# A change to a kernel

A Trainium2 kernel in Tile. Each change is traced through the code before it is run; then its result is given, and at the end why.

## The inputs

From the reference program:

~~~python
D_MODEL = 1024
BATCH = 1
SEQ = 128
DEPTH = 4
DEC_BATCH = 1
DEC_SEQ = 512
PAST_LEN = 128
GRID_W = 64
N_MIXERS = 4
N_REPEAT = DEPTH // N_MIXERS
HEAD_DIM = 64
N_HEADS = D_MODEL // HEAD_DIM
N_KV_HEADS = N_HEADS // 4
Q_BLOCK = 128
NA_WIN_ROWS = 8
NA_WIN_COLS = 16
NA_QCOLS = 16
NA_KCOLS = 32
SWA_WINDOW = 128
MLA_Q_LORA = 256
MLA_KV_LORA = 128
MLA_NOPE = 64
MLA_ROPE = 32
MLA_V = 64
FFN_HIDDEN = ((8 * D_MODEL + 3 * 256 - 1) // (3 * 256)) * 256
ROPE_THETA = 10000.0
EPS = 1e-6
NEG_INF = -1e30
kernel_name = 'hybrid_dit_prefix_context_step'
~~~

The reference program's inputs, by name, type and shape:

~~~text
x_prompt: float32 [1, 128, 1024]
x_sample: float32 [1, 512, 1024]
cache_na_k: float32 [1, 1, 128, 16, 64]
cache_na_v: float32 [1, 1, 128, 16, 64]
cache_swa_k: float32 [1, 1, 128, 4, 64]
cache_swa_v: float32 [1, 1, 128, 4, 64]
cache_mla_ckv: float32 [1, 1, 128, 128]
cache_mla_kpe: float32 [1, 1, 128, 32]
cache_gqa_k: float32 [1, 1, 128, 4, 64]
cache_gqa_v: float32 [1, 1, 128, 4, 64]
c: float32 [1, 1024]
c_ctx: float32 [1024]
norm1_g: float32 [4, 1024]
norm2_g: float32 [4, 1024]
w_mod: float32 [4, 1024, 6144]
b_mod: float32 [4, 6144]
na_w_qkv: float32 [1, 1024, 3072]
na_q_g: float32 [1, 64]
na_k_g: float32 [1, 64]
na_rpb: float32 [1, 16, 15, 31]
na_w_o: float32 [1, 1024, 1024]
swa_w_qkv: float32 [1, 1024, 1536]
swa_q_g: float32 [1, 64]
swa_k_g: float32 [1, 64]
swa_sink: float32 [1, 16]
swa_w_o: float32 [1, 1024, 1024]
mla_w_dq: float32 [1, 1024, 256]
mla_q_lora_g: float32 [1, 256]
mla_w_uq: float32 [1, 256, 1536]
mla_q_nope_g: float32 [1, 64]
mla_q_pe_g: float32 [1, 32]
mla_w_dkv: float32 [1, 1024, 160]
mla_kv_lora_g: float32 [1, 128]
mla_k_pe_g: float32 [1, 32]
mla_w_ukv: float32 [1, 128, 2048]
mla_k_nope_g: float32 [1, 64]
mla_w_o: float32 [1, 1024, 1024]
gqa_w_qkv: float32 [1, 1024, 1536]
gqa_q_g: float32 [1, 64]
gqa_k_g: float32 [1, 64]
gqa_w_o: float32 [1, 1024, 1024]
ffn_w_gate: float32 [4, 1024, 2816]
ffn_w_up: float32 [4, 1024, 2816]
ffn_w_down: float32 [4, 2816, 1024]
~~~

## The kernel

This version passes the check below. Parts that the changes do not touch are left out, as marked.

~~~python
import contextlib
import itertools
import numpy as np
import concourse.bass as bass
from concourse import mybir
F32 = mybir.dt.float32
F32R = mybir.dt.float32r
AF = mybir.ActivationFunctionType
ALU = mybir.AluOpType
AX = mybir.AxisListType
P = 128
D = 1024
ND = 8
NL = 512
NP = 128
T = 640
NTT = 5
DEPTH = 4
NH = 16
HD = 64
HID = 2816
NF = 22
EPS = 1e-6
NEG = -1e30
COLS = ((0, 320), (320, 640))
PERM64 = np.array([*range(0, 16), *range(32, 48), *range(16, 32), *range(48, 64)])
PERM32 = np.array([*range(0, 8), *range(16, 24), *range(8, 16), *range(24, 32)])
NAME = ("na", "swa", "mla", "gqa")
BLK = 512
SLOTS = 4
MORE = {"whi": 5, "wlo": 5, "sum": 4}
PAIRS = ((0, 3), (3, 6), (6, 9), (9, 11))
HALF = ND // 2
LAST, EDGE = 2, 2
MODW, BURST = 256, 4
LEADS = ((3, 2, 1), (3, 2, 1), None, (3.5, 2.25, 1))
AHEAD = 100
def _kp(w):
    n = w.shape[1]
    return w.reshape(-1, P, n).transpose(1, 0, 2)
def weight_plan():
    plan = []
    def add(key, k, n, fn):
        plan.append((key, k, n, fn))
    def head_cols(base, g, perm):
        return np.concatenate([base + (4 * g + i) * HD + perm for i in range(4)])
    def pick(name, cols):
        return lambda a: _kp(a[name][0])[:, :, cols]
    for L in range(DEPTH):
        if L == 2:
            def low(a):
                w = np.concatenate([a["mla_w_dq"][0], a["mla_w_dkv"][0]], axis=1)
                return _kp(w)[:, :, np.concatenate([np.arange(384), 384 + PERM32])]
# ... lines 54 to 60 left out
        else:
# ... lines 62 to 68 left out
            for g in range(4):
                if L or g:
                    add((L, "q", g), 8, 256, pick(name, head_cols(0, g, perm)))
                if L == 0 and g:
                    add((L, "k", g), 8, 256, pick(name, head_cols(1024, g, perm)))
                if L == 0:
                    add((L, "v", g), 8, 256, pick(name, 2048 + 256 * g + np.arange(256)))
        for d in range(ND):
            add((L, "wo", d), 8, P, pick(NAME[L] + "_w_o", np.arange(d * P, d * P + P)))
        for f in range(NF):
            for nm in ("gate", "up"):
                add((L, nm, f), 8, P,
                    lambda a, L=L, nm=nm, f=f: _kp(a["ffn_w_" + nm][L][:, f * P:(f + 1) * P]))
        for p, (i0, i1) in enumerate(PAIRS):
            for d in range(ND):
                rows = np.concatenate([np.arange(f * P, (f + 1) * P) for i in range(i0, i1) for f in (i, i + NF // 2)])
                add((L, "down", p, d), 2 * (i1 - i0), P,
                    lambda a, L=L, d=d, rows=rows: _kp(a["ffn_w_down"][L][rows, d * P:(d + 1) * P]))
    return plan
PLAN = weight_plan()
WIDX, NBLK = {}, 0
# ... lines 90 to 93 left out
COL = {"na_q": 0, "na_k": 1, "mla_qn": 2, "mla_kn": 3, "cq0": 4, "cq1": 5, "ckv": 6}
NCOL = 7
ROW_SPEC = [[("na_k_g", 64)],
# ... lines 97 to 100 left out
ROW, NROW = {}, [0]
# ... lines 102 to 106 left out
def rope_tables(half):
    quarter = half // 2
    inv = (np.float32(10000.0) ** (-np.arange(quarter, dtype=np.float32) / np.float32(quarter))).astype(np.float32)
    t = np.arange(NL)
    ang = np.concatenate([(t // 64).astype(np.float32)[:, None] * inv,
                          (t % 64).astype(np.float32)[:, None] * inv], axis=1)
    c = np.ones((T, half), np.float32)
    s = np.zeros((T, half), np.float32)
    c[:NL] = np.cos(ang)
    s[:NL] = np.sin(ang)
    tab = np.concatenate([c, c, -s, s], axis=1).astype(np.float32)
    return np.ascontiguousarray(tab.reshape(NTT, P, 4 * half).transpose(1, 0, 2))
# ... lines 119 to 132 left out
def swa_masks():
    q = np.arange(P)[:, None]
    k = np.arange(P)[None]
    left = np.where(k >= q, 0.0, NEG)
    right = np.where(k <= q, 0.0, NEG)
    z = np.zeros((P, P))
    return np.concatenate([z, left, z, right, z], axis=1).astype(np.float32)
def to_perm(a):
    return a.reshape(8, 8, 8, *a.shape[1:]).swapaxes(0, 1).reshape(a.shape)
def host_arrays(a):
# ... lines 143 to 152 left out
    def fm(x):
        return np.ascontiguousarray(x.T.reshape(ND, P, -1).transpose(1, 0, 2))
# ... lines 155 to 164 left out
    cols = [np.tile(a[n][0], 2) for n in ("na_q_g", "na_k_g", "mla_q_nope_g", "mla_k_nope_g")]
    cols += [a["mla_q_lora_g"][0, :P], a["mla_q_lora_g"][0, P:], a["mla_kv_lora_g"][0]]
    h["cols"] = np.ascontiguousarray(np.stack(cols, axis=1))
    for L in range(DEPTH):
# ... lines 169 to 189 left out
    def kdup(k, perm):
        kt = k[0, 0][:, :, perm].transpose(2, 1, 0)
        return np.ascontiguousarray(np.concatenate([kt, kt], axis=0))
# ... lines 193 to 202 left out
OUTS = {"y": (P, ND, T), "nk0": (P, 1024), "nv0": (P, 1024), "nk1": (P, 256), "nv1": (P, 256),
        "nckv": (P, 128), "nkpe": (P, 32), "nk3": (P, 256), "nv3": (P, 256)}
def host_results(r):
    y = r["y"].transpose(1, 0, 2).reshape(D, T).T
    inv64, inv32 = np.argsort(PERM64), np.argsort(PERM32)
    def heads(x, n, inv=None):
        x = x.reshape(P, n, HD)
        if inv is not None:
            x = x[:, :, inv]
        return np.ascontiguousarray(x[None, None])
    return (np.ascontiguousarray(y[NL:])[None], np.ascontiguousarray(y[:NL])[None],
            heads(r["nk0"], 16), heads(r["nv0"], 16), heads(r["nk1"], 4, inv64), heads(r["nv1"], 4),
            np.ascontiguousarray(r["nckv"][None, None]), np.ascontiguousarray(r["nkpe"][:, inv32][None, None]),
            heads(r["nk3"], 4, inv64), heads(r["nv3"], 4))
class Net:
    def __init__(self, nc, tc, a, o, depth=DEPTH):
        self.nc, self.tc, self.a, self.o, self.depth = nc, tc, a, o, depth
        self.flip, self.flop = 0, 0
        self.slots(None)
    def mm(self, out, lhsT, rhs, start, stop):
        self.nc.tensor.matmul(out, lhsT=lhsT, rhs=rhs, start=start, stop=stop, skip_group_check=True)
    def alt(self, out, in_, share=0.5):
        self.flip += share
        if self.flip >= 1:
            self.flip -= 1
            self.nc.scalar.copy(out, in_)
        else:
            self.nc.vector.tensor_copy(out, in_)
    def banks(self, kind):
        self.kind = {"ffn": {"big": (1, 6), "sm": (1, 2)}, "narrow": {"S": (1, 3), "tp": (1, 2), "sm": (1, 3)},
                     "wide": {"S": (2, 2), "tp": (1, 2), "sm": (1, 2)}}[kind]
        return self.tc.tile_pool(name=f"ps_{kind}", bufs=1, reuse_waits="tile", space=bass.MemoryType.PSUM)
    def ps(self, name="sm"):
        n, bufs = self.kind[name]
        return self.psum.tile([P, 512] if n == 1 else [P, 2, 512], F32, tag=name, name=name, bufs=bufs)
    def weights(self, key, part=None):
        i, k, n, per = WIDX[key]
        nc, out = self.nc, []
        for j, k0 in enumerate(range(0, k, per)):
            if part not in (None, j):
                continue
            w = (min(k0 + per, k) - k0) * n
            raw = self.slot("raw")
            nc.sync.dma_start(raw[:, :w], self.a["wall"][i + j, :, :w])
            self.flop += 0 if self.more else 1
            hi, lo = self.two(raw[:, :w], nc.gpsimd if self.flop >= 1 else nc.vector)
            self.flop -= self.flop >= 1
            out += [(hi[:, c:c + n], lo[:, c:c + n]) for c in range(0, w, n)]
        return out
    def two(self, raw, eng):
        hi, lo = (self.slot(n)[:, :raw.shape[1]] for n in ("whi", "wlo"))
        self.nc.scalar.copy(hi, raw)
        eng.tensor_tensor(lo, raw, hi.bitcast(F32), ALU.subtract)
        return hi, lo
    def slots(self, more):
        self.more = more
        self.free = {n: [f"{n}{i}" for i in range(SLOTS)] for n in ("raw", "whi", "wlo")}
        if more:
            for n, k in MORE.items():
                self.free[n] = self.free.get(n, []) + [f"{n}_{i}" for i in range(k)]
    def slot(self, name):
        tag = self.free[name].pop(0)
        self.free[name].append(tag)
        pool = self.more if "_" in tag else self.wp
        return pool.tile([P, BLK], F32 if name in ("raw", "sum") else F32R, tag=tag, name=name)
    def row(self, name):
        o, w = ROW[name]
        return self.rows[:, o:o + w]
    def load_rows(self, L, pool):
        self.rows = self.load("rows", [P, NROW[L]], self.a[f"rows{L}"], pool)
    def col(self, name):
        i = COL[name]
        return self.cols[:, i:i + 1]
    def run(self):
        nc, tc = self.nc, self.tc
        with tc.tile_pool(name="const", bufs=1, reuse_waits="tile") as self.cp, \
                tc.tile_pool(name="wp", bufs=1, reuse_waits="tile") as self.wp:
            self.constants()
            for L in range(self.depth):
                self.layer(L)
    def load(self, name, shape, src, pool=None, dt=F32):
        t = (pool or self.cp).tile(shape, dt, tag=name, name=name)
        self.nc.sync.dma_start(t, src)
        return t
    def constants(self):
        nc, a, cp = self.nc, self.a, self.cp
        cond = self.load("cond", [P, 2 * ND + 30], a["cond"])
        self.silu = nc.scalar.activation(cond, cond, AF.Silu)
        self.cond = cond
        self.x = cp.tile([P, ND, T], F32, tag="x", name="x")
        self.rstd = cp.tile([P, T], F32, tag="rstd", name="rstd")
        self.mods = {}
        self.mod_done = {}
        self.sq = {}
    def more_constants(self):
        nc, a, cp = self.nc, self.a, self.cp
        consts = self.load("consts", [P, 264], a["consts"])
        self.ident, self.ones, self.sel = consts[:, :P], consts[:, P:2 * P], consts[:, 2 * P:]
        self.bmod = self.load("bmod", [P, DEPTH, 48], a["bmod"])
        self.ng = self.load("ng", [P, DEPTH, 2, ND], a["ng"])
        self.cols = self.load("cols", [P, NCOL], a["cols"])
        self.eps = cp.tile([P, 1], F32, tag="eps", name="eps")
        nc.vector.memset(self.eps, EPS)
        nc.vector.tensor_scalar(self.col("na_q"), self.col("na_q"), HD ** -0.5, None, ALU.mult)
        nc.vector.scalar_tensor_tensor(self.col("mla_qn"), self.col("mla_qn"), 96 ** -0.5, self.col("mla_kn"),
                                       ALU.mult, ALU.mult)
    def mod_tiles(self, L):
        if L not in self.mods:
            self.mods[L] = (self.cp.tile([P, 48, 2], F32, tag="mod", name="mod", bufs=2),
                            self.cp.tile([P, 2, ND, 2], F32, tag="moda", name="moda", bufs=2))
        return self.mods[L]
    def mod_first(self, b, pool):
# ... lines 315 to 318 left out
        for k in range(ND):
            raw = pool.tile([P, 512], F32, tag="raw1", name="raw1", bufs=12)
# ... lines 321 to 323 left out
        ev = pool.tile([P, P], F32, tag="modev", name="modev", bufs=2)
# ... lines 325 to 327 left out
        def pick(x):
            return x.rearrange("p (s d) c -> p s d c", s=2)[:, :, 2 * b:2 * b + 2]
# ... lines 330 to 334 left out
    def mod_part(self, L, c0, pool):
# ... lines 336 to 347 left out
        ev = pool.tile([P, w], F32, tag="modev", name="modev")
# ... lines 349 to 351 left out
        for i in range(n):
            self.mm(tp[:, 8 * i:8 * i + 8], ev[:, i * P:(i + 1) * P], self.sel, True, True)
        for i in range(n):
            b = self.bmod[:, L, f0 + i:f0 + 4 * n:n].unsqueeze(2).to_broadcast([P, 4, 2])
            nc.vector.tensor_tensor(mod[:, f0 + i:f0 + 4 * n:n], tp[:, 8 * i:8 * i + 8].rearrange(
                "p (j c) -> p j c", j=4), b, ALU.add)
        for m, at in ((0, 8), (1, 32)):
            lo, hi = max(at, f0), min(at + ND, f0 + 4 * n)
            if lo < hi:
                g = self.ng[:, L, m, lo - at:hi - at].unsqueeze(2).to_broadcast([P, hi - lo, 2])
                nc.vector.scalar_tensor_tensor(moda[:, m, lo - at:hi - at], mod[:, lo:hi], 1.0, g, ALU.add, ALU.mult)
        yield
    def mod_load(self, pool):
        if self.mod_todo:
            L, c, k0 = self.mod_todo.pop(0)
            raws = []
            for k in range(k0, k0 + BURST):
                raws.append(pool.tile([P, 4 * MODW], F32, tag="rawm", name="rawm", bufs=BURST))
                self.nc.sync.dma_start(raws[-1], self.a["wmod"][L, k * P:(k + 1) * P, c:c + 4 * MODW])
            self.mod_raw.append(raws)
    def mod_parts(self, L, c0, c1, pool):
        self.mod_done[L] = c1
        cs = range(c0, c1, 4 * MODW)
        self.mod_todo, self.mod_raw = [(L, c, k0) for c in cs for k0 in range(0, ND, BURST)], []
        self.mod_load(pool)
        yield
        for c in cs:
            yield from self.mod_part(L, c, pool)
    def fill(self, n):
        for _ in range(n):
            while self.filler:
                try:
                    next(self.filler[0])
                    break
                except StopIteration:
                    self.filler.pop(0)
    def flush(self):
        while self.filler:
            self.fill(1)
    def mcol(self, L, i, d, c):
        return self.mods[L][0][:, 8 * i + d, c:c + 1]
    def stat(self, pool, d, halves=(0, 1), src=None):
        nc = self.nc
        c0, c1 = COLS[halves[0]][0], COLS[halves[-1]][1]
        if d not in self.sq:
            self.sq[d] = pool.tile([P, T], F32, tag="t", name="t", bufs=4)
        sq, acc = self.sq[d], self.sq[0]
        for s, s0, s1 in src or [(self.x[:, d, c0:c1], c0, c1)]:
            nc.scalar.activation(sq[:, s0:s1], s, AF.Square)
        if 0 < d < ND - 1:
            self.last = nc.vector.tensor_tensor(acc[:, c0:c1], acc[:, c0:c1], sq[:, c0:c1], ALU.add)
        elif d == ND - 1:
            out = [self.ps("big" if "big" in self.kind else "S")[:, :320] for _ in halves]
            for x, st, sp in ((acc, True, False), (sq, False, True)):
                for i, h in zip(halves, out):
                    self.mm(h, self.ones, x[:, COLS[i][0]:COLS[i][1]], st, sp)
            for i, h in zip(halves, out):
                r = self.rstd[:, COLS[i][0]:COLS[i][1]]
                if self.silu is None:
                    nc.scalar.activation(r, h, AF.Ln, bias=self.eps)
                else:
                    with self.tc.issue_after(self.silu.ins):
                        pre = nc.scalar.preload_act_table_set("natural_log_exp_and_others")
                    with self.tc.issue_after(pre.ins):
                        nc.scalar.activation(r, h, AF.Ln, bias=self.eps)
                    self.silu = None
                nc.scalar.activation(r, r, AF.Exp, scale=-0.5)
            if halves[-1]:
                self.sq = {}
    def new_act(self):
        hi = self.cp.tile([P, T], F32R, tag="hh", name="hh", bufs=ND)
        lo = self.cp.tile([P, T], F32R, tag="hl", name="hl", bufs=ND)
        return hi, lo
    def make_h(self, pool, L, n, ds=range(ND), src=None):
        nc = self.nc
        moda = self.mods[L][1]
        self.h = self.h if ds[0] else []
        for d in ds:
            hi, lo = self.new_act()
            u = pool.tile([P, T], F32, tag="u", name="u", bufs=2)
            for c, (c0, c1) in enumerate(((0, NL), (NL, T))):
                s = src[d] if src is not None and c == 0 else self.x[:, d, c0:c1]
                nc.vector.scalar_tensor_tensor(u[:, c0:c1], s, moda[:, n, d, c:c + 1], self.rstd[:, c0:c1],
                                               ALU.mult, ALU.mult)
            for c, (c0, c1) in enumerate(((0, NL), (NL, T))):
                nc.scalar.activation(hi[:, c0:c1], u[:, c0:c1], AF.Identity, bias=self.mcol(L, 3 * n, d, c))
            for c, (c0, c1) in enumerate(((0, NL), (NL, T))):
                nc.vector.scalar_tensor_tensor(lo[:, c0:c1], u[:, c0:c1], self.mcol(L, 3 * n, d, c),
                                               hi.bitcast(F32)[:, c0:c1], ALU.add, ALU.subtract)
            self.h.append((hi, lo))
    def mm3(self, out, x, w, start, stop):
        self.mm(out, x[0], w[0], start, False)
        self.mm(out, x[0], w[1], False, False)
        self.mm(out, x[1], w[0], False, stop)
    def proj_first(self, key, n, evac):
        acc = []
        while len(acc) < NTT:
            name = "S" if len(acc) < 3 else "tp"
            b = self.ps(name)
            acc += [b[:, :n]] if self.kind[name][0] == 1 else [b[:, i, :n] for i in range(2)]
        for k, w in enumerate(self.weights(key)):
            hh, hl = self.h[k]
            for t in range(NTT):
                ts = slice(t * P, (t + 1) * P)
                self.mm3(acc[t], (hh[:, ts], hl[:, ts]), w, k == 0, k == ND - 1)
        for t in range(NTT):
            evac(t, acc[t])
    def proj(self, key, n, evac):
        ws = self.weights(key)
        for t in range(NTT):
            ts = slice(t * P, (t + 1) * P)
            acc = self.ps()[:, :n]
            for k in range(ND):
                hh, hl = self.h[k]
                self.mm3(acc, (hh[:, ts], hl[:, ts]), ws[k], k == 0, k == ND - 1)
            evac(t, acc)
            yield
    def feat(self, halves, ws, acts, L, i, d):
        n = len(ws)
        for k, ((wh, wl), (ah, al)) in enumerate(zip(ws, acts)):
            for w, x, st, sp in ((wh, ah, k == 0, False), (wh, al, False, False), (wl, ah, False, k == n - 1)):
                for b, bank in halves.items():
                    self.mm(bank, w, x[:, COLS[b][0]:COLS[b][1]], st, sp)
        self.residual(L, i, d, halves)
    def halves_first(self, weights, acts, L, i, n, after, step=None):
        def one(bs, d, w):
            self.feat({b: self.ps("big")[:, :320] for b in bs}, w, acts, L, i, d)
            after(bs, d)
        for d in range(ND - n):
            one((0, 1), d, weights(d))
        ws = {d: weights(d) for d in range(ND - n, ND)}
        for b in range(2):
            for d, w in ws.items():
                one((b,), d, w)
                if b and step:
                    step(d)
        for d in range(ND - n if step else 0):
            step(d)
    def residual(self, L, i, d, halves):
        for b, p0, p1, c in ((0, 0, 320, 0), (1, 0, 192, 0), (1, 192, 320, 1)):
            if b in halves:
                xs = self.x[:, d, b * 320 + p0:b * 320 + p1]
                self.last = self.nc.vector.scalar_tensor_tensor(xs, halves[b][:, p0:p1], self.mcol(L, i, d, c), xs,
                                                                ALU.mult, ALU.add)
    def sub(self, eng, out, a, b):
        return eng.tensor_tensor(out, a, b, ALU.subtract)
    def scaled(self, pool, L, halves, d, raws):
        nc = self.nc
        if d not in raws:
            raws[d] = pool.tile([P, T], F32, tag="a", name="raw", bufs=12)
        c0, c1 = COLS[halves[0]][0], COLS[halves[-1]][1]
        for c, (s0, s1) in enumerate(((0, NL), (NL, T))):
            s0, s1 = max(s0, c0), min(s1, c1)
            if s0 < s1:
                y, x, g = raws[d][:, s0:s1], self.x[:, d, s0:s1], self.mods[L][1][:, 1, d, c:c + 1]
                if len(halves) == 2:
                    nc.gpsimd.tensor_scalar(y, x, g, None, ALU.mult)
                else:
                    nc.scalar.activation(y, x, AF.Copy, scale=g)
    def make_b(self, pool, L, B, raws):
        nc = self.nc
        lo, hi = slice(0, 320), slice(320, T)
        t3 = [pool.tile([P, 2, 320], F32, tag="a", name="raw", bufs=12) for _ in range(HALF // 2)]
        slots = [self.new_act() for _ in range(ND)]
        for tag, w in (("c", T), ("d", 320)):
            slots += [[pool.tile([P, w], F32R, tag=x + tag, name=x, bufs=HALF) for x in ("hh", "hl")] for _ in range(HALF)]
        shift = self.mods[L][0][:, 24:24 + ND]
        more = pool.tile([P, ND + HALF], F32, tag="more", name="more")
        self.sub(nc.gpsimd, more[:, :ND], shift[:, :, 1], shift[:, :, 0])
        self.sub(nc.gpsimd, more[:, ND:], shift[:, HALF:, 0], shift[:, :HALF, 0])
        done = []
        def two(name, slot, c, x, bias=None, eng=nc.vector):
            h, l = (y[:, c] for y in slots[slot])
            if bias is None:
                nc.scalar.copy(h, x)
                done.append(self.sub(eng, l, x, h.bitcast(F32)))
            else:
                nc.scalar.activation(h, x, AF.Identity, bias=bias)
                done.append(eng.scalar_tensor_tensor(l, x, bias, h.bitcast(F32), ALU.add, ALU.subtract))
            B.setdefault(name, []).append((h, l))
        def raw(d, c):
            with contextlib.ExitStack() as st:
                if len(done) >= 2:
                    st.enter_context(self.tc.issue_after(done[-2].ins))
                nc.vector.tensor_tensor(raws[d][:, c], raws[d][:, c], self.rstd[:, c], ALU.mult)
        for d in range(ND):
            raw(d, lo)
            two(("11", "21")[d // HALF], d, lo, raws[d][:, lo], shift[:, d, 0:1])
            yield
        for i in range(HALF):
            for d in (i, i + HALF):
                raw(d, hi)
                p, m = raws[d][:, NL:], more[:, d:d + 1]
                nc.scalar.activation(p, p, AF.Identity, bias=m)
            a, b, t = raws[i], raws[i + HALF], t3[i // 2][:, i % 2]
            self.sub(nc.vector, t, b[:, hi], a[:, hi])
            self.sub(nc.gpsimd, a[:, hi], a[:, hi], a[:, lo])
            two("T1", i, hi, a[:, hi])
        for i in range(HALF):
            a, b, t = raws[i], raws[i + HALF], t3[i // 2][:, i % 2]
            nc.vector.tensor_tensor(a[:, lo], t, a[:, lo], ALU.add)
            two("T2", ND + i, lo, a[:, lo], shift[:, i + HALF, 0:1])
            self.sub(nc.gpsimd, b[:, lo], b[:, lo], a[:, lo])
        for i in range(HALF):
            two("T3", ND + i, hi, t3[i // 2][:, i % 2], more[:, ND + i:ND + i + 1])
        for i in range(HALF):
            two("T4", ND + HALF + i, lo, raws[i + HALF][:, lo], eng=nc.gpsimd)
        for i in range(HALF):
            two("22", i + HALF, hi, raws[i + HALF][:, hi], shift[:, i + HALF, 0:1])
        yield
    def make_a(self, L, name, i):
# ... lines 563 to 574 left out
    def block(self, out, A, B, start, stop, eng=None):
        h, l = self.two(A, eng or self.nc.vector)
        for k, (xh, xl) in enumerate(B):
            c = slice(k * P, (k + 1) * P)
            self.mm(out, h[:, c], xh, start and k == 0, False)
            self.mm(out, h[:, c], xl, False, False)
            self.mm(out, l[:, c], xh, False, stop and k == len(B) - 1)
    def gate_up(self, fp, L, name, i, B, pair):
        nc = self.nc
        up = name == "up"
        A = self.make_a(L, name, i)
        eng = nc.vector if i else nc.gpsimd
        a, b, d = (self.ps("big")[:, :320] for _ in range(3))
        t = fp.tile([P, 3, 320], F32, tag="sv", name="sv", bufs=2)
        s1, v1, v2 = (t[:, m] for m in range(3))
        if not up:
            pair.extend(fp.tile([P, T], F32, tag="t", name="y", bufs=4) for _ in range(2))
        def add(out, x, y):
            nc.vector.tensor_tensor(out, x, y, ALU.add)
        def result(r, c, src, v=None):
            y = pair[r][:, 320 * c:320 * c + 320]
            if not up:
                if v is not None:
                    add(y, src, v)
                self.silu = nc.scalar.activation(y, src if v is None else y, AF.Silu)
            elif v is None:
                nc.vector.tensor_tensor(y, y, src, ALU.mult)
            else:
                add(v, src, v)
                nc.gpsimd.tensor_tensor(y, y, v, ALU.mult)
# ... lines 605 to 624 left out
        if up:
            for r in (1, 0):
                hi, lo = (fp.tile([P, T], F32R, tag="a", name=n, bufs=12) for n in ("ah", "al"))
# ... lines 628 to 631 left out
    def layer(self, L):
        nc, tc, a = self.nc, self.tc, self.a
        self.filler = []
        self.o_act = []
        with self.banks("narrow" if L < 2 else "wide") as self.psum:
            with tc.tile_pool(name=f"norm{L}", bufs=1, reuse_waits="tile") as sp:
                if L == 0:
                    self.first_norm(sp)
                else:
                    self.make_h(sp, L, 0)
            (Na, Swa, Mla, Gqa3)[L](self, L).run()
        with self.banks("ffn") as self.psum:
            self.rest(L)
    def first_norm(self, pool):
        nc, a = self.nc, self.a
        xperm = pool.tile([P, ND, NL], F32, tag="xperm", name="xperm")
        nc.sync.dma_start(self.x[:, :, NL:], a["x"][:, :, NL:])
        for d in range(0, ND, 2):
            nc.sync.dma_start(xperm[:, d:d + 2], a["xperm"][:, d:d + 2])
        self.more_constants()
        for d in range(ND):
            self.stat(pool, d, src=[(xperm[:, d], 0, NL), (self.x[:, d, NL:], NL, T)])
        for b in range(4):
            self.mod_first(b, pool)
            self.make_h(pool, 0, 0, range(2 * b, 2 * b + 2), [xperm[:, d] for d in range(ND)])
    def out_part(self, L, part):
        for d in range(ND):
            ws = self.weights((L, "wo", d), part)
            for b in range(2):
                self.feat({b: self.ps()[:, :320]}, ws, self.o_act[4 * part:4 * part + 4], L, 2, d)
                yield
    def rest(self, L):
        nc, tc, a = self.nc, self.tc, self.a
        with tc.tile_pool(name=f"ffn{L}", bufs=1, reuse_waits="tile") as fp:
            self.slots(fp)
            todo = 0
            if L + 1 < self.depth:
                c0 = self.mod_done.get(L + 1, 0)
                todo = (6144 - c0) // (4 * MODW) * (ND // BURST) + 1 - 2 * EDGE
                self.filler = [self.mod_parts(L + 1, c0, 6144, fp)]
            B, raws = {}, {}
            B_steps = self.make_b(fp, L, B, raws)
            def after_wo(b, d):
                self.stat(fp, d, b)
                self.scaled(fp, L, b, d, raws)
            def first_half(d):
                with tc.issue_after(self.last.ins):
                    next(B_steps)
            self.halves_first(lambda d: self.weights((L, "wo", d), 1), self.o_act[4:], L, 2, LAST,
                              after_wo, first_half)
            self.fill(EDGE)
            done = 0
            pairs = [[] for _ in range(NF // 2)]
            mats = [(n, i) for i in range(NF // 2) for n in ("gate", "up")]
            gens = {}
            def ahead(m):
                n, i = mats[m]
                gens[m] = self.gate_up(fp, L, n, i, B, pairs[i])
                next(gens[m])
            ahead(0)
            ahead(1)
            next(gens[0])
            next(gens[1])
            next(B_steps)
            for part, (i0, i1) in enumerate(PAIRS):
                if part:
                    ahead(2 * i0)
                for m in range(2 * i0, 2 * i1):
                    if m > 1:
                        next(gens[m])
                    next(gens[m])
                    if 0 < m < 2 * i1 - 1:
                        ahead(m + 1)
                    next(gens[m])
                    while done < todo * (m + 1) // len(mats):
                        self.fill(1)
                        done += 1
                acts = [x for p in pairs[i0:i1] for x in p]
                if part < len(PAIRS) - 1:
                    for d in range(ND):
                        ws = self.weights((L, "down", part, d))
                        self.feat({b: self.ps("big")[:, :320] for b in range(2)}, ws, acts, L, 5, d)
                else:
                    def after(b, d):
                        if L + 1 < self.depth:
                            self.stat(fp, d, b)
                        elif b[-1]:
                            nc.scalar.dma_start(self.o["y"][:, d], self.x[:, d])
                    self.halves_first(lambda d: self.weights((L, "down", part, d)), acts, L, 5, LAST, after)
            self.flush()
            self.slots(None)
class Attn:
    def __init__(self, net, L):
        self.net, self.L, self.nc = net, L, net.nc
        self.o, self.V, self.hd = {}, {}, {}
        self.sink = None
        self.jobs, self.events = [], {}
        self.fast = True
    def run(self):
        with self.net.tc.tile_pool(name=f"attn{self.L}", bufs=1, reuse_waits="tile") as self.ap:
            self.net.load_rows(self.L, self.ap)
            self.body()
    def job(self, gen, n, t0, t1):
        self.jobs.append([gen, n, t0, t1, 0])
    def at(self, t, fn, *args):
        self.events.setdefault(t, []).append((fn, args))
    def tick(self, t):
        for job in list(self.jobs):
            gen, n, t0, t1, _ = job
            while job in self.jobs and (t >= t1 or job[4] < n * (t - t0) / (t1 - t0)):
                job[4] += 1
                try:
                    next(gen)
                except StopIteration:
                    self.jobs.remove(job)
        for fn, args in self.events.pop(t, ()):
            fn(*args)
    def now(self, *gens):
        for g in gens:
            for _ in g:
                pass
    def units(self):
        self.fast = False
        for u in range(16):
            self.half_pair(u // 4, u // 2 % 2, u % 2)
        self.tick(16)
    def tile(self, shape, tag, bufs=1, dt=F32):
        return self.ap.tile(shape, dt, tag=tag, name=tag, bufs=bufs)
    def rms(self, ss, width, eps=None):
        nc = self.nc
        shape = list(ss.shape)
        t = self.tile([P, 3, 24], "rms", 2)
# ... lines 764 to 779 left out
    def ssq(self, src, groups):
        nc = self.nc
        n = src.shape[1]
        sq = self.tile([P, n], "sqh", 2)
        if self.fast:
            nc.scalar.activation(sq, src, AF.Square)
        else:
            nc.gpsimd.tensor_tensor(sq, src, src, ALU.mult)
        for out, c0, nh, w in groups:
            nc.vector.tensor_reduce(out, sq[:, c0:c0 + nh * w].rearrange("p (h e) -> p h e", h=nh), axis=AX.X,
                                    op=ALU.add)
    def times(self, x, s, nh, w, eng=None):
        n = x.shape[1]
        x4 = x.rearrange("p t (h e) -> p t h e", h=nh)
        (eng or self.nc.vector).tensor_tensor(x4, x4, s.unsqueeze(3).to_broadcast([P, n, nh, w]), ALU.mult)
    def rope_tab(self, tab, g, gx, half, scale, out):
        nc = self.nc
        n2 = 2 * half
        gs = self.tile([P, 2 * n2], "gs")
        nc.vector.tensor_scalar(gs[:, :n2], self.net.row(g), scale, None, ALU.mult)
        nc.vector.tensor_scalar(gs[:, n2:], self.net.row(gx), scale, None, ALU.mult)
        nc.vector.tensor_tensor(out, tab, gs.unsqueeze(1).to_broadcast([P, NTT, 2 * n2]), ALU.mult)
        return out[:, :, :n2], out[:, :, n2:]
    def rope(self, x, nh, half, tab):
        nc = self.nc
        A, B = tab
        w = 2 * half
        t2 = self.tile([P, NTT, nh * w], "ropet")
# ... lines 808 to 819 left out
    def stack(self, dst, rows, src, gain=None):
        r = slice(rows, rows + 64)
        self.split(dst[0:64], dst[64:128], src[r], None if gain is None else gain[r])
    def split(self, hi, lo, src, gain=None):
        nc = self.nc
        if gain is None:
            nc.scalar.copy(hi, src)
            nc.vector.tensor_tensor(lo, src, hi.bitcast(F32), ALU.subtract)
        else:
            nc.scalar.activation(hi, src, AF.Copy, scale=gain)
            nc.vector.scalar_tensor_tensor(lo, src, gain, hi.bitcast(F32), ALU.mult, ALU.subtract)
    def double(self, t, r, o):
        self.nc.sync.dma_start(t[o].bitcast(F32), t[r].bitcast(F32))
    def tr(self, out, in_):
        self.nc.tensor.transpose(out, in_, self.net.ident)
    def trs(self, x, c, n):
        out = self.tile([P, self.tiles * P], "trs", 2)[:, :n * P]
        for t0 in range(0, n, 4):
            t1 = min(t0 + 4, n)
            tp = self.net.ps("tp")
            for t in range(t0, t1):
                self.tr(tp[:, (t - t0) * P:(t - t0 + 1) * P], x[:, t, c])
            self.net.alt(out[:, t0 * P:t1 * P], tp[:, :(t1 - t0) * P])
        return out
    def softmax(self, s, w, bias=None, sink=None):
        nc = self.nc
        st = self.tile([P, 4], "st", 8)
        nm, den, rd, es = st[:, 0:1], st[:, 1:2], st[:, 2:3], st[:, 3:4]
        p = self.tile([P, w], "p", self.pbufs)
# ... lines 849 to 851 left out
        else:
# ... lines 853 to 855 left out
            nc.scalar.activation(p, p, AF.Exp, bias=nm, scale=-1.0, accum_out=den)
        if sink is not None:
            nc.scalar.activation(es, sink[0], AF.Exp, bias=nm)
            nc.vector.tensor_tensor(den, den, es, ALU.add)
# ... lines 860 to 862 left out
    def pv(self, out, lists):
        n = len(lists[0])
        for i in range(n):
            for e in range(2):
                v, pt, c = lists[e][i]
                o = out[64 * e:64 * e + 64]
                if len(pt.shape) == 3:
                    o = o.rearrange("p (a b) -> p a b", a=2)
                else:
                    o = o[:, c:c + pt.shape[1]]
                self.net.mm(o, v, pt, i == 0, i == n - 1)
    def prompt(self, h0, n, scores, values):
# ... lines 875 to 880 left out
        st = self.tile([P, 4, 4], "stp", 2)
        nm, den, rd, es = (st[:, i, :n] for i in range(4))
        nc.vector.tensor_reduce(nm, s.rearrange("p (a b) -> p a b", a=n), axis=AX.X, op=ALU.max, negate=True)
        sink = self.sink
        if sink is not None:
            nc.vector.tensor_tensor(nm, nm, sink[1][:, h0:h0 + n], ALU.min)
        p = self.tile([P, w], "pp")
        for i in range(n):
            nc.scalar.activation(p[:, i * P:(i + 1) * P], s[:, i * P:(i + 1) * P], AF.Exp, bias=nm[:, i:i + 1],
                                 accum_out=den[:, i:i + 1])
        if sink is not None:
            nc.vector.tensor_tensor(es, nm, sink[0][:, h0:h0 + n], ALU.add)
            nc.scalar.activation(es, es, AF.Exp)
# ... lines 894 to 901 left out
        pt = self.tile([P, w], "ptp")
# ... lines 903 to 909 left out
    def half_pair(self, g, pr, hf):
        net = self.net
        u = 4 * g + 2 * pr + hf
        vals = self.blocks(g, pr, hf, u)
        with net.tc.high_priority(offset=AHEAD):
            o = net.ps()[:, :256]
            self.pv(o, vals)
            self.put_o(self.o_tile(2 * g + pr), o, hf)
        if hf == 1:
            self.prompt_group(g, pr)
    def put_o(self, dst, o, hf):
        self.put(dst, slice(hf * 256, (hf + 1) * 256), o)
    def o_tile(self, pair):
        if pair not in self.o:
            if pair >= self.direct:
                self.o[pair] = self.net.new_act()
            elif self.L == 0:
                if not self.o:
                    self.opr = self.tile([P, self.direct, P], "opr")
                self.o[pair] = (self.net.x[:, pair, :NL], self.opr[:, pair])
            else:
                self.o[pair] = self.tile([P, T], "o", self.direct)
        return self.o[pair]
    def put(self, dst, c, src, view=lambda x: x):
        if isinstance(dst, tuple) and dst[0].dtype == F32R:
            hi, lo = (view(x[:, c]) for x in dst)
            self.split(hi, lo, src)
        elif isinstance(dst, tuple):
            self.net.alt(view(dst[0][:, c] if c.stop <= NL else dst[1]), src)
        else:
            self.net.alt(view(dst[:, c]), src)
    def o_split(self, pair):
        o = self.o[pair]
        hi, lo = self.net.new_act()
        if isinstance(o, tuple):
            self.split(hi[:, :NL], lo[:, :NL], o[0])
            self.split(hi[:, NL:], lo[:, NL:], o[1])
        else:
            self.split(hi, lo, o)
        self.o[pair] = (hi, lo)
    def acts(self, n):
        for p in range(len(self.net.o_act), n):
            if p < self.direct:
                self.o_split(p)
                yield
            self.net.o_act.append(self.o[p])
class Full(Attn):
    def blocks(self, g, pr, hf, u):
        net = self.net
        pt = self.tile([P, 20 * P], "pt", 2)
# ... lines 960 to 977 left out
class Mha:
    pbufs, direct, tiles = 4, 5, NTT
    def body(self):
        net, L = self.net, self.L
# ... lines 982 to 1002 left out
    def new_raw(self):
        return self.tile([P, NTT, 256], "qs", self.rawbufs)
    def proj_raw(self, u, g):
        x = self.new_raw()
        self.raw[u, g] = x
        yield from self.net.proj((self.L, u, g), 256, lambda t, acc: self.net.alt(x[:, t], acc))
    def norm_heads(self, x):
        ss = self.tile([P, NTT, 4], "ss", 3)
        for t in range(NTT):
            self.ssq(x[:, t], [(ss[:, t], 0, 4, 64)])
            yield
        self.rms(ss, HD)
        yield
        self.times(x, ss, 4, 64)
        yield
    def prep_q_pair(self, g, pr, gain):
        tl = self.trs(self.raw["q", g], slice(pr * P, (pr + 1) * P), NTT)
        for e in range(2):
            q = self.tile([P, T], "q", 4, F32R)
            yield
            self.stack(q, 64 * e, tl, gain)
            self.hd[4 * g + 2 * pr + e] = q
        yield
    def score(self, out, q, kh, kl):
        self.net.mm(out, q, kh, True, False)
        self.net.mm(out, q, kl, False, True)
    def prompt_group(self, g, pr):
        i0 = 2 * pr
        self.prompt(4 * g + i0, 2, lambda e, out: self.score(out, self.hd[4 * g + i0 + e][:, NL:],
                                                             *self.kp(g, i0 + e)),
                    lambda e: self.val(g, i0 + e, 5))
class Na(Mha, Attn):
    rawbufs, nsteps, pg, pp = 4, 15, 14, 5
    win = ((0, (0, 1)), (64, (6, 7)), (192, (7, 8)), (256, (2, 3)))
    def setup(self):
        self.Vs, self.K = {}, {}
    def load_x(self):
        for d in range(ND):
            self.nc.sync.dma_start(self.net.x[:, d, :NL], self.net.a["x"][:, d, :NL])
    def start(self):
        net, nc = self.net, self.nc
        q, k = self.new_raw(), self.new_raw()
        self.raw["q", 0], self.raw["k", 0] = q, k
        def evac(t, acc):
            nc.scalar.copy(q[:, t], acc[:, :256])
            nc.vector.tensor_copy(k[:, t], acc[:, 256:512])
        net.proj_first((0, "A"), 512, evac)
        for _ in self.proj_v(0):
            pass
    def next_products(self, g):
        return [self.proj_raw("q", g), self.proj_raw("k", g), self.proj_v(g)]
    def proj_v(self, g):
        nc, net = self.nc, self.net
        V = self.tile([P, 6, 256], "v", 2)
        self.V[g] = V
        nc.sync.dma_start(V[:, 4], net.a["cv0"][:, g * 256:(g + 1) * 256])
        yield from net.proj((0, "v", g), 256, lambda t, acc: net.alt(V[:, t if t < 4 else 5], acc))
        nc.scalar.dma_start(net.o["nv0"][:, g * 256:(g + 1) * 256], V[:, 5])
        vs = self.tile([P, 3, 256], "vs", 2)
        nc.scalar.copy(vs[0:64], V[64:128, 0:3])
        nc.vector.tensor_copy(vs[64:128], V[0:64, 1:4])
        self.Vs[g] = vs
    def val(self, g, i, s):
        c = slice(i * HD, (i + 1) * HD)
        return self.V[g][:, s, c] if s < 6 else self.Vs[g][:, s - 6, c]
    def prep_group(self, g):
        nc, net = self.nc, self.net
        q, k = self.raw["q", g], self.raw["k", g]
        yield from self.norm_heads(q)
        yield from self.norm_heads(k)
        ko = self.tile([P, 256], "kout")
        gr = net.row("na_k_g").unsqueeze(1).to_broadcast([P, 4, 64])
        nc.gpsimd.tensor_tensor(ko.rearrange("p (h e) -> p h e", h=4), k[:, 4].rearrange("p (h e) -> p h e", h=4), gr,
                                ALU.mult)
        nc.scalar.dma_start(net.o["nk0"][:, g * 256:(g + 1) * 256], ko)
    def kp(self, g, i):
        k = self.K[4 * g + i][0]
        return k[:, 0, NL:T], k[:, 1, NL:T]
    def prep_pair(self, g, pr):
# ... lines 1082 to 1084 left out
        for e in range(2):
            h = 4 * g + 2 * pr + e
            k = self.tile([P, 2, 768], "k", 4, F32R)
            r, o = slice(64 * e, 64 * e + 64), slice(64 - 64 * e, 128 - 64 * e)
            craw = self.tile([P, P], "craw", 2)
# ... lines 1090 to 1093 left out
            bias = self.tile([P, 3, 384], "bias", 2)
# ... lines 1095 to 1097 left out
    def blocks(self, g, pr, hf, u):
        net = self.net
        pt = self.tile([P, 2, 3, 256], "pt", 2)
# ... lines 1101 to 1117 left out
    def values(self, g, pr, e, hf, pt):
        i = 2 * pr + e
        out = [(self.val(g, i, 4), pt[:, 2], 0)]
        for jj in range(2):
            for u in range(2):
                out.append((self.val(g, i, self.win[2 * hf + jj][1][u]), pt[:, u, jj * P:(jj + 1) * P], jj * P))
        return out
    def put_o(self, dst, o, hf):
        def view(x):
            return x.rearrange("p (r c l) -> p c r l", r=8, c=8)[:, 4 * hf:4 * hf + 4]
        self.put(dst, slice(0, NL), o.rearrange("p (c r l) -> p c r l", c=4, r=8), view)
class Gqa(Mha):
    rawbufs, nsteps, pg, pp = 3, 5, 10, 3
    def setup(self):
        net, nc, L = self.net, self.nc, self.L
        rt = self.tile([P, NTT, 128], "ropet")
        nc.sync.dma_start(rt, net.a["rope64"])
        nm = NAME[L]
        self.ktab = self.rope_tab(rt, nm + "_k_g", nm + "_k_gx", 32, 1.0, self.new_raw()[:, :, :128])
        self.qtab = self.rope_tab(rt, nm + "_q_g", nm + "_q_gx", 32, HD ** -0.5, self.tile([P, NTT, 128], "qtab"))
    def start(self):
        net, nc, L = self.net, self.nc, self.L
        k, V = self.tile([P, NTT, 256], "ktok"), self.tile([P, 6, 256], "v")
        def evac(t, acc):
            nc.scalar.copy(k[:, t], acc[:, :256])
            nc.vector.tensor_copy(V[:, t if t < 4 else 5], acc[:, 256:512])
# ... lines 1144 to 1152 left out
    def next_products(self, g):
        return [self.proj_raw("q", g)]
    def val(self, g, i, s):
        return self.Vall[:, s, g * HD:(g + 1) * HD]
    def prep_group(self, g):
# ... lines 1158 to 1163 left out
        k = self.tile([P, 2, 768], "k", 2, F32R)
        c = slice((g // 2) * P, (g // 2) * P + P)
        r, o = slice(64 * e, 64 * e + 64), slice(64 - 64 * e, 128 - 64 * e)
        craw = self.tile([P, P], "craw")
# ... lines 1168 to 1176 left out
    def kp(self, g, i):
        return self.kg[g][:, 0, T:], self.kg[g][:, 1, T:]
    def prep_pair(self, g, pr):
        yield from self.prep_q_pair(g, pr, None)
class Swa(Gqa, Attn):
    def setup(self):
        super().setup()
        net = self.net
        r = net.row("swa_sink")
        neg = self.tile([P, 16], "nsink")
        self.nc.vector.tensor_scalar(neg, r, -1.0, None, ALU.mult)
        self.sink = (r, neg)
        self.mask = net.load("swamask", [P, 5 * P], net.a["swamask"], self.ap)
    def blocks(self, g, pr, hf, u):
        net, k = self.net, self.kg[g]
        pt = self.tile([P, 2, 4, 256], "pt", 2)
# ... lines 1193 to 1216 left out
    def values(self, g, pr, e, hf, pt):
        v = lambda s: self.val(g, 0, s)
        if hf == 0:
            return [(v(4), pt[:, 0], 0), (v(0), pt[:, 1], 0), (v(1), pt[:, 2], 0), (v(2), pt[:, 3, P:], P)]
        return [(v(4), pt[:, 3], 0), (v(1), pt[:, 0, :P], 0), (v(2), pt[:, 1], 0), (v(3), pt[:, 2], 0)]
class Gqa3(Gqa, Full):
    def scores(self, h, out, j, k0, k1):
        k = self.kg[h // 4]
        self.score(out, self.hd[h][:, j * P:(j + 1) * P], k[:, 0, k0:k1], k[:, 1, k0:k1])
class Mla(Full):
    pbufs, direct, tiles = 4, 0, 6
    def body(self):
        pool, net = self.ap, self.net
        self.kpe = self.tile([P, 768], "kpe", 1, F32R)
        self.cc = self.tile([P, 2, P], "ckvc", 1, F32R)
        self.qtab_tile = self.tile([P, NTT, 64], "qtab")
        self.eps = self.tile([P, 12], "eps")
        self.sv = self.tile([P, NTT], "sv")
        with net.tc.tile_pool(name="low", bufs=1, reuse_waits="tile") as self.ap:
            self.low_rank()
        with net.tc.tile_pool(name="heads", bufs=1, reuse_waits="tile") as self.ap:
            self.Q, self.ktok = {}, {}
            self.now(self.products_q(0), self.products_k(0))
            for g in range(4):
                self.job(self.prep_pair(g, 1), 6, 4 * g, 4 * g + 0.75)
                if g < 3:
# ... lines 1243 to 1246 left out
                    self.job(self.prep_pair(g + 1, 0), 6, 4 * g + 2.75, 4 * g + 3.5)
            self.at(10, lambda: self.now(self.acts(4)))
            self.job(net.out_part(2, 0), 16, 10, 16)
            self.first_group()
# ... lines 1251 to 1253 left out
    def low_rank(self):
        net, nc, a = self.net, self.nc, self.net.a
        rt = net.load("rope32", [P, NTT, 64], a["rope32"], self.ap)
        self.ktab = self.rope_tab(rt, "mla_k_pe_g", "mla_k_pe_gx", 16, 1.0, self.tile([P, NTT, 64], "ktab"))
        self.qtab = self.rope_tab(rt, "mla_q_pe_g", "mla_q_pe_gx", 16, 96 ** -0.5, self.qtab_tile)
        low = self.tile([P, NTT, 416], "low")
        net.proj_first((2, "A"), 416, lambda t, acc: net.alt(low[:, t], acc))
        self.cq = [self.low_t(low, i * P, f"cq{i}") for i in range(2)]
        self.ckv = self.low_t(low, 256, "ckv")
        craw = net.load("craw", [P, P], a["ckvT"], self.ap)
        self.split(self.cc[:, 0], self.cc[:, 1], craw)
        ss = self.tile([P, 3, NTT], "ss3")
# ... lines 1266 to 1276 left out
        kv = self.tile([P, P], "kvout")
# ... lines 1278 to 1285 left out
        kp4 = self.tile([P, NTT, P], "kp4")
        nc.vector.tensor_copy(kp4.rearrange("p t (a b) -> p t a b", a=4),
                              kpe.unsqueeze(2).to_broadcast([P, NTT, 4, 32]))
        raw = self.tile([P, 768], "kper")
# ... lines 1290 to 1296 left out
    def low_t(self, low, c, gain):
        hi, lo = self.net.new_act()
        for t0, t1 in ((0, 4), (4, 5)):
            tp = self.net.ps("tp")[:, :(t1 - t0) * P]
            for t in range(t0, t1):
                self.tr(tp[:, (t - t0) * P:(t - t0 + 1) * P], low[:, t, c:c + P])
            self.split(hi[:, t0 * P:t1 * P], lo[:, t0 * P:t1 * P], tp, self.net.col(gain))
        return hi, lo
    def acc(self, g, i):
        b = self.net.ps(("sm", "S", "tp")[i % 3] if g == 0 else "sm")
        return b[:, 0] if len(b.shape) == 3 else b
    def products_q(self, g):
        net = self.net
        q = self.tile([P, NTT, 384], "qs", 2)
        ws = net.weights((2, "uq", g))
        for t in range(NTT):
            ts = slice(t * P, (t + 1) * P)
            acc = self.acc(g, t)[:, :384]
            for i in range(2):
                net.mm3(acc, (self.cq[i][0][:, ts], self.cq[i][1][:, ts]), ws[i], i == 0, i == 1)
            net.alt(q[:, t], acc)
            yield
        self.Q[g] = q
    def products_k(self, g):
        net, nc = self.net, self.nc
        k = self.tile([P, 6, 256], "ktok")
        V = self.tile([P, 6, 256], "v", 2)
        ws = net.weights((2, "ukv", g))
        for t in range(6):
            acc = self.acc(g, t + 5)
# ... lines 1327 to 1339 left out
    def val(self, g, i, s):
        return self.V[g][:, s, i * HD:(i + 1) * HD]
    def prep_group(self, g):
        net, nc = self.net, self.nc
        q, k = self.Q[g], self.ktok[g]
        ss = self.tile([P, 2, NTT, 4], "ss", 2)
# ... lines 1346 to 1348 left out
        sk = self.tile([P, 6, 4], "sk", 2)
# ... lines 1350 to 1364 left out
        pe = self.tile([P, 2, T], "pes", 1, F32R)
# ... lines 1366 to 1368 left out
    def first_group(self):
        net, nc = self.net, self.nc
        q, k = self.Q[0], self.ktok[0]
        ss, sk = self.tile([P, 2, NTT, 4], "ss", 2), self.tile([P, 6, 4], "sk", 2)
# ... lines 1373 to 1378 left out
        for e in range(2):
            x = self.tile([P, T], "qn", 3, F32R)
# ... lines 1381 to 1385 left out
        pe2 = self.tile([P, NTT, P], "pe2")
# ... lines 1387 to 1394 left out
        for e in range(2):
            z = self.tile([P, T], "qpe", 2, F32R)
# ... lines 1397 to 1399 left out
        for e in range(2):
            r, o = slice(64 * e, 64 * e + 64), slice(64 - 64 * e, 128 - 64 * e)
            y = self.tile([P, 2, 768], "k", 2, F32R)
# ... lines 1403 to 1411 left out
        self.pe = self.tile([P, 2, T], "pes", 1, F32R)
        self.split(self.pe[:, 0], self.pe[:, 1], self.trs(q, slice(256, 384), NTT))
    def spread(self, dst, src):
        for b in range(4):
            self.nc.sync.dma_start(dst[32 * b:32 * b + 32].bitcast(F32), src[:, b // 2].bitcast(F32))
    def prep_pair(self, g, pr):
# ... lines 1418 to 1422 left out
        for e in range(2):
            x = self.tile([P, T], "qn", 3, F32R)
            self.stack(x, 64 * e, tl, net.col("mla_qn"))
            z = self.tile([P, T], "qpe", 2, F32R)
# ... lines 1427 to 1432 left out
        for e in range(2):
            r, o = slice(64 * e, 64 * e + 64), slice(64 - 64 * e, 128 - 64 * e)
            y = self.tile([P, 2, 768], "k", 2, F32R)
# ... lines 1436 to 1439 left out
    def score(self, out, q, k, qpe, kpe):
        net = self.net
        net.mm(out, q, k[:, 0], True, False)
        net.mm(out, q, k[:, 1], False, False)
        net.mm(out, qpe, kpe, False, True)
    def scores(self, h, out, j, k0, k1):
        q, k, qpe = self.hd[h]
        c = slice(j * P, (j + 1) * P)
        self.score(out, q[:, c], k[:, :, k0:k1], qpe[:, c], self.kpe[:, k0:k1])
    def prompt_group(self, g, pr):
        def scores(e, out):
            q, k, qpe = self.hd[4 * g + 2 * pr + e]
            self.score(out, q[:, NL:], k[:, :, T:], qpe[:, NL:], self.kpe[:, T:])
        self.prompt(4 * g + 2 * pr, 2, scores, lambda e: self.val(g, 2 * pr + e, 5))
def build(h, depth=DEPTH):
    import concourse.bacc as bacc
    import concourse.tile as tile
    nc = bacc.Bacc("TRN2", target_bir_lowering=False, num_devices=1, dynamic_dma_scratch_size=1024)
    a = {k: nc.dram_tensor("in_" + k, v.shape, F32, kind="ExternalInput").ap() for k, v in h.items()}
    o = {k: nc.dram_tensor("out_" + k, s, F32, kind="ExternalOutput").ap() for k, s in OUTS.items()}
    with tile.TileContext(nc, schedule_with_timeline_sim=True) as tc:
        Net(nc, tc, a, o, depth).run()
    return nc
def kernel(**inputs):
    from concourse.bass_utils import run_bass_kernel_spmd
    h = host_arrays({k: np.asarray(v) for k, v in inputs.items()})
    nc = build(h)
    r = run_bass_kernel_spmd(nc, [{"in_" + k: v for k, v in h.items()}], core_ids=[0])
    got = r.results[0]
    return host_results({k: np.asarray(got["out_" + k]) for k in OUTS})
~~~

## The check

Each version is built for the chip and then run in the instruction-level simulator with its race detector on. The run must end, and the outputs must be finite and agree with the reference within bounds. A version can fail by a data race, a semaphore race, a deadlock, NaN or inf, wrong values, a read of memory that it has not written, or a refusal by the build. The simulator fills memory that was never written with NaN and refuses most reads of bytes that still belong to an earlier tile. Tile gives a tile its slot at its first write; tiles of one tag take their slots in the order in which the code first writes them, while other ready work may be reordered; a deadlock over slots is found when the kernel is built. The race detector takes semaphore waits and drains, with what follows from them, as order. Queue order serves between TensorE's matmuls and transposes, except in the row-tile case below; on another engine it does not order a compute instruction's write after an earlier compute instruction's read, whatever the distance. It also counts as data races, when nothing orders them, two engines on one PSUM bank and 32-partition quadrant, reads included; two matmuls from different row tiles of one tiling mode into one bank and quadrant; and two Pool instructions in which different Q7 cores both read or both write the same 16 partitions, the cores being counted from each operand's start partition. A wait on an engine's compute instruction covers its earlier compute instructions. Most reads of SBUF or PSUM bytes last written under another tensor's name are refused, padding included.

## Change 1, to the kernel above

~~~diff
--- before.py
+++ after.py
@@ -393,7 +393,7 @@
     def stat(self, pool, d, halves=(0, 1), src=None):
         nc = self.nc
         c0, c1 = COLS[halves[0]][0], COLS[halves[-1]][1]
-        if d not in self.sq:
+        if d or 0 not in self.sq:
             self.sq[d] = pool.tile([P, T], F32, tag="t", name="t", bufs=4)
         sq, acc = self.sq[d], self.sq[0]
         for s, s0, s1 in src or [(self.x[:, d, c0:c1], c0, c1)]:
@@ -483,9 +483,9 @@
         for b in range(2):
             for d, w in ws.items():
                 one((b,), d, w)
-                if b and step:
+                if b and step and d >= HALF:
                     step(d)
-        for d in range(ND - n if step else 0):
+        for d in range(HALF if step else 0):
             step(d)
     def residual(self, L, i, d, halves):
         for b, p0, p1, c in ((0, 0, 320, 0), (1, 0, 192, 0), (1, 192, 320, 1)):
@@ -677,7 +677,7 @@
             def first_half(d):
                 with tc.issue_after(self.last.ins):
                     next(B_steps)
-            self.halves_first(lambda d: self.weights((L, "wo", d), 1), self.o_act[4:], L, 2, LAST,
+            self.halves_first(lambda d: self.weights((L, "wo", d), 1), self.o_act[4:], L, 2, ND,
                               after_wo, first_half)
             self.fill(EDGE)
             done = 0
~~~

### Trace

1. The diff, hunk by hunk.
 - `stat`: the test becomes `if d or 0 not in self.sq`, so each call with d > 0 takes a fresh `[P, T]` tile of tag "t" (bufs 4). Only d = 0 keeps its tile across calls.
 - `halves_first`: `step(d)` runs in the b = 1 loop only for d >= 4, and the trailing loop runs `range(HALF)`, which is 4 trips.
 - `rest`: the wo call passes n = ND = 8 in place of LAST = 2. This touches the tags raw/whi/wlo, "big", "t", "a" and hh/hl. No shape or bufs changes.

2. Fresh "t" tiles: is any column read that the new tile lacks? For wo, b = 0 and d = 0, `sq[0]` is made and columns 0:320 are squared. For d = 1, a fresh tile gets 0:320, and `acc[:, c0:c1] + sq[:, c0:c1]` reads exactly those. At d = 7, `x[:, COLS[i][0]:COLS[i][1]]` takes 0:320 of acc and of the new tile. In b = 1, d = 0 finds 0 in `self.sq` and writes 320:640 of the same acc; d = 1..7 again square 320:640 and read only that. `if halves[-1]` leaves the dictionary intact at (0,) and clears it at (1,). Each read has its write in the same call or in acc.

3. The other callers of `stat`. In the last down, n stays 2: d = 0..5 take both halves, then d = 6, 7 at b = 0, then d = 6, 7 at b = 1 with new tiles. Each uses only its own c0:c1, and acc has both halves from d = 0..5. In `first_norm` each d is called once, so nothing differs there.

4. Can four "t" slots starve? Live at once are acc plus the tiles still being added. A d > 0 tile is finished after its add (or its d = 7 matmul), so three slots circulate for 14 tiles. The former order already kept acc alive past the fourth later tile, so a slot is not tied to rotation. The demand is now lower: tiles 6 and 7 are no longer held between halves. The "y" tiles of `gate_up` come after this in code order.

5. Weight slots. `ws = {d: weights(d) for d in range(ND - n, ND)}` now holds d = 0..7 before the first matmul. For wo, 8 x 128 columns at 512 per block gives two blocks, and `part` = 1 picks one, so each d takes one whi and one wlo. `slots(fp)` gives 4 + 5 = 9 of each, so 8 are held with one to spare. raw has 4, but each is finished after its `two`. No `fill` runs inside this call, and the local `two` in `make_b` uses its own tiles, so nothing else draws on whi there. `weights(d) for d in range(ND - n)` is empty. No starvation.

6. Step counts. `first_half` ignores d apart from calling `next(B_steps)`. Formerly 2 + 6 = 8 calls; now d = 4..7 gives 4, then 4 more, again 8. The generator stops at the yield of its eighth trip, and the later `next(B_steps)` runs the remainder. The down call has step None, so both loops do nothing.

7. Does the first trip read its inputs too early? It comes after b = 1, d = 4. `raw(0, lo)` needs `raws[0][:, :320]`, written by `scaled` at b = 0, and `rstd[:, :320]`, written by the Exp at b = 0, d = 7. Both precede it. The later hi trips follow all of b = 1, when rstd 320:640 and the hi halves exist.

8. hh/hl slots: eight each, with `o_act[4:]` read until the last wo matmul at b = 1, d = 7. Would the earlier steps need more than four? Trips 0..3 run at d = 4..7 and need four tiles; `o_act[0:4]` was consumed by part 0, so four are free. Trips 4..7 come after d = 7 and take the others once PE has finished. Their wait points backward in code order, so no cycle forms.

9. `scaled`: halves always has length 1, so `nc.scalar.activation(y, x, AF.Copy, scale=g)` replaces the Pool form for d = 0..5. It is a [P, 1] scale from SBUF, and the Trainium skill allows a per-partition pointer operand as an ACTIVATE scale. Tag "a" holds 8 raws + 2 t3 = 10 of 12.

10. PSUM: each `one((b,), d, w)` takes a single "big" bank of 6 with its own start. `residual` on b = 1 covers 0:192 and 192:320 of the bank. The `issue_after(self.last.ins)` edges point to earlier Vector instructions. At d = 7 `last` is the residual, also earlier.

11. `make_a`, parts of `gate_up` and the attention starts are left out; the edited lines add no reads to them. The riskiest access is trips 0..3 taking hh/hl tiles while `o_act[4:]` is live, closed by `d >= HALF`. Next comes holding eight weight pairs, closed by MORE's 5 plus SLOTS' 4. No fault was found; the forecast is a pass.

Verdict before the run: it passes the check (chance of passing: 90 in 100).

### Result

The version passed the check. It also gave the right result on a Trainium2 chip.

## Why change 1 passed

A near version deadlocked:

~~~text
DeadlockException: Deadlock detected!
Tile raw_5235 (needed by I-5236, InstDMACopy from kernel.py::568) is waiting for a slot of tag 'raw1' of pool 'wp' (bufs=1); all of that tag's slots are held by raw_5197.
Tile raw_5239 (needed by I-5240, InstDMACopy from kernel.py::568) is waiting for a slot of tag 'raw3' of pool 'wp' (bufs=1); all of that tag's slots are held by raw_5201.
Tile t_4878 (needed by I-4879, InstActivation from kernel.py::400) is waiting for a slot of tag 't' (without tag= or offset=, a tile's tag is its name) of pool 'ffn0' (bufs=4); all of that tag's slots are held by t_4803, t_4821, t_4840, t_4859.
[cut]
~~~

From that version to this one:

~~~diff
--- before.py
+++ after.py
@@ -394,5 +394,5 @@
         nc = self.nc
         c0, c1 = COLS[halves[0]][0], COLS[halves[-1]][1]
-        if d not in self.sq:
+        if d or 0 not in self.sq:
             self.sq[d] = pool.tile([P, T], F32, tag="t", name="t", bufs=4)
         sq, acc = self.sq[d], self.sq[0]
~~~

Passing `ND` makes `halves_first` visit all eight d for b = 0 and then all eight for b = 1. The place that could break is tag "t", with `bufs=4`.

With `if d not in self.sq`, the eight tiles made at b = 0 are reused at b = 1, so none is released before its b = 1 Square. The fifth has no slot. The near version's message shows this: `t_4878`, first written by an InstActivation, waits while `t_4803, t_4821, t_4840, t_4859` hold all four. Those are likely d = 0..3 and the waiter d = 4. The message does not name d.

The b = 1 half cannot run first: its "big" banks follow, in code order, the bank that the d = 7 sum at b = 0 writes, and that sum needs the missing tiles. The `raw1` and `raw3` waits are likely consequences.

With `if d or 0 not in self.sq` only `sq[0]` spans both halves. Every other tile ends at its add, or at d = 7 at its matmul, so three slots serve 14 tiles. Each call reads only the columns it squared, and acc gets both halves. The deciding rule, from the check's rules for Tile and the message: a tile holds its slot until its last access, and one tag's tiles are taken in code order.

The trace in hindsight. Step 4 decided it: acc stays, and "three slots circulate for 14 tiles" recounts as seven d twice. Steps 2 and 3 give the matching column check. Step 10's single "big" bank leaves out the second one that `stat` takes inside `one` at d = 7. Recounted: 9 whi slots against 8 held, 8 generator calls, 10 of 12 "a" tiles.

Step 11 ranks hh/hl first and omits "t", though the near version broke at "t". Step 8's "consumed by part 0" rests on left-out lines except for the printed `net.out_part(2, 0)`; the pass settles that this build finds slots. The chip run gave the right result.

To carry over. When a loop is reordered so that one half is finished for all d before the other starts, count the tiles of each tag that stay live between the halves against `bufs`, and check whether any tile kept in a dictionary across halves needs to be.
